# A change to a kernel

A Trainium2 kernel in raw Bass. Each change is traced through the code before it is run; then its result is given, and at the end why.

## The inputs

From the reference program:

~~~python
D_MODEL = 1024
BATCH = 1
SEQ = 512
DEPTH = 2
DEC_BATCH = 8
DEC_SEQ = 4
PAST_LEN = 2048
PAGE_SIZE = 128
HEAD_DIM = 64
A_HEADS = 4
B_HEADS = 6
C_HEADS = 6
A_W = A_HEADS * HEAD_DIM
B_W = B_HEADS * HEAD_DIM
C_W = C_HEADS * HEAD_DIM
MIX_W = A_W + B_W + C_W
CHUNK = 128
PATTERNS = ((128, 1), (512, 4), (2048, 16))
MAX_WINDOW = 2048
QBLK = 128
ROT_DIM = HEAD_DIM // 4
ROPE_THETA = 500000.0
CONV_W = 4
DELTA_CHUNK = 64
N_GROUPS = 4
EXP_PER_GROUP = 8
N_EXPERTS = N_GROUPS * EXP_PER_GROUP
TOP_K = 2
D_EXPERT = 256
MOE_TOKEN_BLOCK = 1024
EPS = 1e-6
PROJ_SIZES = (A_W, A_W, B_W, B_W, B_W, C_W, C_W, C_W, C_W, C_HEADS, C_HEADS)
PROJ_W = 2 * A_W + 3 * B_W + 4 * C_W + 2 * C_HEADS
kernel_name = 'hymba_gmlp_dilated_gdn_hmoe_step'
_drawn_inputs = setup_inputs
def setup_inputs(seed: int = 0) -> dict:
    key = jax.random.key(seed)
    ks = jax.random.split(key, 24)
    f32 = jnp.float32
    win_rows = min(MAX_WINDOW, PAST_LEN)
    def nrm(k, shape, scale):
        return jax.random.normal(k, shape, f32) * scale
    dt = jnp.exp(jax.random.uniform(ks[13], (DEPTH, C_HEADS), f32, math.log(1e-3), math.log(1e-1)))
    return {
        'x_prompt': nrm(ks[0], (BATCH, SEQ, D_MODEL), 1.0),
        'x_sample': nrm(ks[1], (DEC_BATCH, DEC_SEQ, D_MODEL), 1.0),
        'cache_win_k': nrm(ks[2], (DEPTH, DEC_BATCH, win_rows, B_HEADS, HEAD_DIM), 1.0),
        'cache_win_v': nrm(ks[3], (DEPTH, DEC_BATCH, win_rows, B_HEADS, HEAD_DIM), 1.0),
        'state_conv': nrm(ks[4], (DEPTH, DEC_BATCH, CONV_W - 1, 3 * C_W), 1.0),
        'state_delta': nrm(ks[5], (DEPTH, DEC_BATCH, C_HEADS, HEAD_DIM, HEAD_DIM), 0.1),
        'norm1_g': 1.0 + nrm(ks[6], (DEPTH, D_MODEL), 0.1),
        'w_in': nrm(ks[7], (DEPTH, D_MODEL, PROJ_W), D_MODEL ** -0.5),
        'a_vnorm_g': 1.0 + nrm(ks[8], (DEPTH, A_W), 0.1),
        'a_ws': nrm(ks[9], (DEPTH, A_HEADS, CHUNK, CHUNK), CHUNK ** -0.5),
        'a_bs': 1.0 + nrm(ks[10], (DEPTH, A_HEADS, CHUNK), 0.1),
        'c_conv_w': nrm(ks[11], (DEPTH, CONV_W, 3 * C_W), 0.5),
        'c_a_log': jnp.log(jax.random.uniform(ks[12], (DEPTH, C_HEADS), f32, 1.0, 16.0)),
        'c_dt_bias': dt + jnp.log(-jnp.expm1(-dt)),
        'c_norm_g': 1.0 + nrm(ks[14], (DEPTH, HEAD_DIM), 0.1),
        'w_out': nrm(ks[15], (DEPTH, MIX_W, D_MODEL), MIX_W ** -0.5),
        'norm2_g': 1.0 + nrm(ks[16], (DEPTH, D_MODEL), 0.1),
        'w_group': nrm(ks[17], (DEPTH, D_MODEL, N_GROUPS), D_MODEL ** -0.5),
        'w_router': nrm(ks[18], (DEPTH, D_MODEL, N_EXPERTS), D_MODEL ** -0.5),
        'w1': nrm(ks[19], (DEPTH, N_EXPERTS, D_MODEL, D_EXPERT), D_MODEL ** -0.5),
        'w3': nrm(ks[20], (DEPTH, N_EXPERTS, D_MODEL, D_EXPERT), D_MODEL ** -0.5),
        'w2': nrm(ks[21], (DEPTH, N_EXPERTS, D_EXPERT, D_MODEL), D_EXPERT ** -0.5),
        'final_g': 1.0 + nrm(ks[22], (D_MODEL,), 0.1),
    }
def setup_inputs(seed=0):
    import zlib
    import numpy as np
    out = dict(_drawn_inputs(seed))
    spreads = {}
    factors = {}
    for name, (base, spread) in spreads.items():
        noise = np.random.default_rng([zlib.crc32(name.encode()), seed]).standard_normal(out[name].shape)
        drawn = base * np.exp(spread * noise) if base else spread * noise
        out[name] = __import__('jax').numpy.asarray(drawn.astype(out[name].dtype))
    for name, factor in factors.items():
        out[name] = (out[name] * factor).astype(out[name].dtype)
    return out
~~~

## The kernel

This version passes the check below. Parts that the changes do not touch are left out, as marked.

~~~python
from contextlib import ExitStack
import numpy as np
import concourse.bass as bass
from concourse import mybir
F32 = mybir.dt.float32
U32 = mybir.dt.uint32
I32 = mybir.dt.int32
ALU = mybir.AluOpType
ACT = mybir.ActivationFunctionType
AX = mybir.AxisListType.X
DEPTH, D, SEQ, DB, DS, PAST = 2, 1024, 512, 8, 4, 2048
NP, KT = SEQ // 128, D // 128
NT = NP + 1
NS = DB * DS
NTOK = SEQ + NS
HD, AH, BH, CH = 64, 4, 6, 6
AW, BW, CW = AH * HD, BH * HD, CH * HD
# ... lines 18 to 21 left out
NE, NG, DE, CAP = 32, 4, 256, 64
EPS = 1e-6
NEG = -1e30
SCALE = HD ** -0.5
ROWS = [128] * NP + [NS]
# ... lines 27 to 29 left out
SLOT = 6144
WIN = 2048
NDIL = (WIN - 512) // 16
def constants():
# ... lines 34 to 95 left out
    at, parts, n = {}, [], 0
    for k, v in t.items():
        v = np.asarray(v, f)
        at[k] = (n, v.shape[0], v.shape[1])
        full = np.zeros((128, v.shape[1]), f)
        full[: v.shape[0]] = v
        parts.append(full)
# ... lines 103 to 108 stand in the diff
    if point not in SIDE_POINTS:
        return []
    n = len(SIDE_POINTS) * t + SIDE_POINTS.index(point)
    if t == NP - 1 and point == SIDE_POINTS[-1]:
        return list(range(n, NSIDE))
# ... lines 114 to 122 left out
def schedule():
# ... lines 124 to 182 left out
    for G in range(2):
        for b in range(4):
            for g in range(3):
                a += [("kd", G, b, g), ("kr", G, b, g)]
        v += [("sd", G), ("sr", G), ("sn", G)]
        v += [("pd", G), ("pr", G), ("pn", G)]
# ... lines 189 to 200 stand in the diff
    ctx = ExitStack()
    with ctx:
        def sb(name, cols, dt=F32, rows=128):
            return ctx.enter_context(nc.sbuf_tensor(name, [rows, cols], dt))
        NCONST = c_dram.shape[1]
        consts = sb("consts", NCONST)
        x = sb("x", NT * D)[:, :].rearrange("p (t d) -> p t d", t=NT)
# ... lines 208 to 215 left out
        idx_top, idx_sc, idx_ga = idx[:, 0:40], idx[:, 40:50], idx[:, 50:60]
        idx_cnt = idx[:, 60:61].bitcast(I32)
        hT = hT_raw[:, :].rearrange("p (k n) -> p k n", k=KT)
        proj = proj_raw[:, :].rearrange("p (t n) -> p t n", t=NT)
        qkv = qkv_raw[:, :].rearrange("p (t n) -> p t n", t=NT)
        def const(name):
            n, r, c = consts_at[name]
            return consts[0:r, n:n + c]
# ... lines 224 to 238 left out
        ssq, rstd = cut(NT), cut(NT)
# ... lines 240 to 295 left out
        h2 = cut(NT * D).rearrange("p (t d) -> p t d", t=NT)
# ... lines 297 to 301 left out
        w_route = qkv_raw[:, 3840:3840 + KT * 36].rearrange("p (k n) -> p k n", k=KT)
# ... lines 303 to 306 left out
        logit = cut(NT * 36).rearrange("p (t n) -> p t n", t=NT)
        glog = cut(NT * 8).rearrange("p (t n) -> p t n", t=NT)
        top = cut(NT * 8).rearrange("p (t n) -> p t n", t=NT)
        el, em, rk, m0, m1, msum = (cut(NT * NE).rearrange("p (t n) -> p t n", t=NT) for _ in range(6))
        over_gate = cut(NT * NE).rearrange("p (t n) -> p t n", t=NT)
        gi, ga, gb, e0, e1, r0, r1, o0, o1, p0, p1, w0, w1_, tq = (cut(NT) for _ in range(14))
        counts = cut(NE + 2)
# ... lines 314 to 317 left out
        psum = [ctx.enter_context(nc.psum_tensor(f"bank{i}", [128, 512], F32)) for i in range(8)]
# ... lines 319 to 327 left out
        pool_stored = lasting("pool_stored")
        scattered = lasting("scattered")
        gathered = [lasting(f"gathered{i}") for i in range(4)]
# ... lines 331 to 335 left out
        aside = lasting("aside")
# ... lines 337 to 346 left out
        vec_filled, vec_drained = signal("vec_filled"), signal("vec_drained")
# ... lines 348 to 350 left out
        squares_ready = signal("squares_ready")
        root_asked = signal("root_asked")
        root_ready = signal("root_ready")
        rows_ready = signal("rows_ready")
# ... lines 355 to 377 left out
        route_loaded = signal("route_loaded")
        route_asked, route_got = signal("route_asked"), signal("route_got")
        masks_ready = signal("masks_ready")
        index_ready = signal("index_ready")
# ... lines 382 to 392 left out
        V_AT = {k: i for i, k in enumerate(v_jobs)}
        assert len(A_AT) == len(a_jobs) and len(V_AT) == len(v_jobs)
        A0, V0 = len(a_jobs), len(v_jobs)
        STORES = 7
# ... lines 397 to 404 left out
        def mid(ap, n):
            return ap[:, None, :].broadcast_to([ap.shape[0], n, ap.shape[1]])
        def inner(ap, n):
            return ap[:, :, None].broadcast_to([ap.shape[0], ap.shape[1], n])
# ... lines 409 to 413 left out
        def win_cols(L, slot, at, c0, n):
            src = layer_of(w_in, L).rearrange("(p k) n -> p k n", k=KT)[:, :, c0:c0 + n]
            dst = ring[:, slot * SLOT + at:slot * SLOT + at + KT * n].rearrange("p (k n) -> p k n", k=KT)
# ... lines 417 to 461 left out
        def leave_layer(eng, L, clears=False):
# ... lines 463 to 488 left out
        def _(sp):
# ... lines 490 to 493 left out
            def used_up(n):
# ... lines 495 to 498 left out
                if n < 14:
                    G, m = (n - 6) // 4, (n - 6) % 4
                    if m < 2:
# ... lines 502 to 508 stand in the diff
                    sp.wait_ge(*used_up(n - 3))
                for dst, src in dmas:
                    sp.dma_start(dst, src).then_inc(slot_full[n % 3], 16)
            with sp.Fori(0, DEPTH) as L:
                lay = {k: layer_of(ins[k], L) for k in ("norm1_g", "norm2_g", "c_norm_g", "c_a_log", "c_dt_bias",
                                                        "state_conv", "c_conv_w", "a_bs", "w_in")}
                for dst, src in ((g1, lay["norm1_g"].rearrange("(p k) -> p k", k=KT)),
# ... lines 516 to 520 left out
                    sp.dma_start(dst, src).then_inc(params_loaded, 16)
# ... lines 522 to 579 left out
        def _(pool):
# ... lines 581 to 586 left out
            with pool.Fori(0, DEPTH) as L:
# ... lines 588 to 593 left out
                pool.dma_start(layer_of(outs["chunk_v_sample"], L).rearrange("b s c -> (b s) c"),
                               proj[0:NS, NP, AV:AV + AW]).then_inc(pool_stored, 16)
                pool.wait_ge(rope_done, 1)
                pool.wait_ge(z_ready, 2)
                for name, c in (("win_k", BK), ("win_v", BV)):
                    pool.dma_start(layer_of(outs[name + "_prompt"], L).rearrange("b (t p) h d -> p (b t) (h d)", p=128),
                                   proj[:, 0:NP, c:c + BW]).then_inc(pool_stored, 16)
                    pool.dma_start(layer_of(outs[name + "_sample"], L).rearrange("b s h d -> (b s) (h d)"),
                                   proj[0:NS, NP, c:c + BW]).then_inc(pool_stored, 16)
                pool.wait_ge(vec_drained, V_AT[("S", NP - 1, 1)] + 1)
                for hh in range(2):
                    pool.dma_start(layer_of(outs["delta_prompt"], L).rearrange("b (g h) k v -> h k (b g) v", h=2)[hh],
# ... lines 606 to 616 stand in the diff
                    pool.dma_start(rows_in[k], x_lists[bass.ds(e * CAP, CAP), :]).then_inc(rows_loaded[k], 16)
                def store_rows(e, k):
                    for c in range(2):
                        pool.dma_start(y_lists[bass.ds(e * CAP, CAP), 512 * c:512 * c + 512],
                                       rows_out[k][CAP * c:CAP * c + CAP, :]).then_inc(rows_stored[k], 16)
                for e in range(3):
                    load_rows(e, e)
                for e in range(2):
                    pool.wait_ge(vec_filled, V0 + 2 * e + 1)
                    load_rows(e + 3, e)
                with pool.Fori(0, (NE - 5) // 3) as i:
                    for k in range(3):
                        pool.wait_ge(vec_filled, i * 6 + (V0 + 2 * (k + 2) + 1))
                        pool.sem_inc(aside, 1)
                        load_rows(i * 3 + (5 + k), (k + 2) % 3)
                        pool.wait_ge(act_drained, i * 6 + (A0 + 2 * k + 2))
                        pool.sem_inc(aside, 1)
                        store_rows(i * 3 + k, k)
                for e in range(NE - 5, NE):
# ... lines 636 to 639 left out
                pool.sem_inc(aside, 1)
                for t in range(NT):
                    if t >= 2:
                        pool.wait_ge(got_used, t - 1)
# ... lines 644 to 650 stand in the diff
        @block.scalar
        def _(act):
            steps = [0]
            roots, asked = [0], [0]
            def get(label):
                act.wait_ge(act_filled, A_AT[label] + 1)
                return a_bank(A_AT[label])
            def root(ap):
                roots[0] += 1
                act.wait_ge(root_asked, roots[0])
                act.activation(ap, ap, ACT.Sqrt).then_inc(root_ready, 1)
# ... lines 662 to 668 left out
            with act.Fori(0, DEPTH) as L:
# ... lines 670 to 672 left out
                for i in range(NCT + 1):
                    if i < NCT:
# ... lines 675 to 679 left out
                        if i % 3 == 0:
                            bank = get(("convR", i // 3))
                            for q in range(4):
                                at = 384 * (i // 3) + 96 * q
# ... lines 684 to 734 left out
                def side(t, point):
                    for n in beside(t, point):
                        if n < 6:
                            name, g = ("bq", "bk")[n % 2], n // 2
                            dst = (qTb, kTb)[n % 2][g]
# ... lines 740 to 802 left out
                for G in range(2):
                    for q in range(12):
# ... lines 805 to 811 left out
                        if qq == 1:
                            root(o_ss)
                    act.wait_ge(sprob_asked, G + 1)
                    act.activation(sprob, sprob, ACT.Exp, bias=s_max[:, 4:5], accum_out=s_sum[:, 0:1]).then_inc(sprob_got, 1)
                for t in range(NT):
                    for h in range(2):
                        bank = get(("mixT", t, h))
# ... lines 819 to 835 stand in the diff
                def hidden_out(k, rnd):
                    act.wait_ge(act_filled, rnd * (2 * EUN) + (A0 + 2 * k + 1))
                    act.activation(hidT[k % 2], a_bank(A0 + 2 * k)[:, 0:128], ACT.Copy).then_inc(act_drained, 1)
# ... lines 839 to 874 left out
        def delta_tile(pe, L, t, job, after, tr, side):
# ... lines 876 to 968 left out
            if prompt:
                for ci, c in enumerate(chunks):
# ... lines 971 to 981 left out
                    for h in range(CH):
                        dst = bank[c:c + 64, 64 * h:64 * h + 64]
# ... lines 984 to 1013 left out
        def _(pe):
            def job(label):
                if label in A_AT:
                    n = A_AT[label]
                    if n >= 4:
                        pe.wait_ge(act_drained, n - 3)
                    return a_bank(n), act_filled
                n = V_AT[label]
                if n >= 4:
                    pe.wait_ge(vec_drained, n - 3)
                return v_bank(n), vec_filled
            def after(label):
                if label in A_AT:
                    pe.wait_ge(act_drained, A_AT[label] + 1)
                else:
                    pe.wait_ge(vec_drained, V_AT[label] + 1)
            def arrived(L, n):
                pe.wait_ge(slot_full[n % 3], L * SLOT_TOTAL[n % 3] + full_at[n])
                pe.sem_inc(aside, 1)
# ... lines 1033 to 1039 left out
            with pe.Fori(0, DEPTH) as L:
# ... lines 1041 to 1054 left out
                def sample_rows(bank, w):
                    n4 = w.shape[2] // 4
                    for k in range(KT):
                        for q in range(4):
                            mm = pe.matmul(bank[NS * q:NS * q + NS, 0:n4], hT[:, k, SEQ:NTOK], w[:, k, n4 * q:n4 * q + n4],
                                           start=k == 0, stop=k == KT - 1)
                    return mm
# ... lines 1062 to 1174 left out
                for G in range(2):
# ... lines 1176 to 1227 left out
                    for j in range(9):
                        for b in range(4):
                            dst = bank[32 * b:32 * b + 32, 0:BW]
# ... lines 1231 to 1238 left out
                    after(("ov", G))
                    bank, done = job(("oT", G))
                    for g in range(3):
                        mm = pe.matmul(bank[:, 16 * g:16 * g + 16], own[:, 128 * g:128 * g + 128], const("token16"), start=True, stop=True)
                    mm.then_inc(done, 1)
                pe.wait_ge(mix_ready, 1)
                for t in range(NT):
                    r = ROWS[t]
                    for h in range(2):
                        bank, done = job(("mixT", t, h))
                        for j, k in enumerate(mix_tiles(t, h)):
# ... lines 1250 to 1290 stand in the diff
                    pe.sem_inc(aside, 1)
                    bank = v_bank(V0 + 2 * k)
                    for c in range(KT):
                        mm = pe.transpose(bank[:, CAP * c:CAP * c + CAP], rows_in[k % 3][:, c::KT], ident[0:CAP, 0:CAP])
                    mm.then_inc(vec_filled, 1)
                def up(k, rnd):
# ... lines 1297 to 1299 left out
                    pe.wait_ge(vec_drained, rnd * (2 * EUN) + (V0 + 2 * k + 1))
                    pe.sem_inc(aside, 1)
# ... lines 1302 to 1372 left out
        def delta_prepare(dve, t, then):
# ... lines 1374 to 1380 left out
            gb = inner(decay[0:r, t, :], w)
# ... lines 1382 to 1384 left out
        def delta_norm(dve, t, then, inv_root):
# ... lines 1386 to 1395 left out
            ins = dve.tensor_tensor(z, z, o, ALU.mult)
# ... lines 1397 to 1400 left out
        def delta_vec(dve, t, then, get, kept, inv_root, side):
# ... lines 1402 to 1464 left out
            if prompt:
                copy(("qdT", t), KQ_[:, 0:CW])
                side(10)
                for ci in range(2):
# ... lines 1469 to 1476 left out
                    for hh in range(2):
                        p = slice(64 * hh, 64 * hh + 64)
                        ins = dve.tensor_tensor(hd(state[p, :])[:, hh::2, :], hd(Sg_[p, :])[:, hh::2, :], hd(bank[p, 0:CW])[:, hh::2, :], ALU.add)
                    kept(ins, ("S", t, ci))
                    side(12 + 2 * ci)
            else:
# ... lines 1483 to 1490 left out
                dve.tensor_tensor(N_[0:r, :], E_[0:r, :], KQ_[0:r, 0:CW], ALU.subtract).then_inc(delta_state, 1)
# ... lines 1492 to 1494 left out
                kept(dve.tensor_tensor(O_[0:r, :], O_[0:r, :], bank[0:r, 0:CW], ALU.add))
                for h in range(CH):
                    p = slice(64 * (h % 2), 64 * (h % 2) + 64)
                    dve.tensor_tensor(BIG_[0:r, :].rearrange("p (b v) -> p b v", b=DB), mid(N_[0:r, 64 * h:64 * h + 64], DB),
                                      inner(const("rowseq")[0:r, :], HD), ALU.mult).then_inc(expand_ready, 1)
                    s4 = S4_[p, 512 * (h // 2):512 * (h // 2) + 512]
                    s4v = s4.rearrange("p (b v) -> p b v", b=DB)
                    then(dve.tensor_tensor(s4v, s4v, inner(ex_cg[p, 12 + DB * h:12 + DB * h + DB], HD), ALU.mult))
# ... lines 1503 to 1571 stand in the diff
            def then(ins):
                steps[0] += 1
                ins.then_inc(vec_step, 1)
                dve.wait_ge(vec_step, steps[0])
            def get(label):
                dve.wait_ge(vec_filled, V_AT[label] + 1)
                return v_bank(V_AT[label])
            def kept(ins, label=None):
                ins.then_inc(vec_drained, 1)
                if label is not None:
                    dve.wait_ge(vec_drained, V_AT[label] + 1)
            def inv_root(ap):
                roots[0] += 1
                dve.reciprocal(ap, ap).then_inc(root_asked, 1)
                dve.wait_ge(root_ready, roots[0])
            def norm_scale():
                then(dve.tensor_scalar(rstd, ssq, 1.0 / D, EPS, ALU.mult, ALU.add))
                inv_root(rstd)
# ... lines 1590 to 1595 left out
            with dve.Fori(0, DEPTH) as L:
# ... lines 1597 to 1618 left out
                for i in range(NCT + 2):
                    if i < NCT:
# ... lines 1621 to 1625 left out
                        for j in range(1, 4):
                            ins = dve.scalar_tensor_tensor(a[:, 0:n], c[:, j:j + n], taps[:, i, 24 + j:25 + j], a[:, 0:n], ALU.mult, ALU.add)
# ... lines 1628 to 1673 left out
                for r, ts, n in groups:
                    v = proj[0:r, ts, AV:AV + AW]
                    then(dve.tensor_tensor(v, v, inner(ln_var[0:r, ts], AW), ALU.mult))
                    ins = dve.tensor_tensor(v, v, mid(v_gain[0:r, :], n), ALU.mult)
# ... lines 1678 to 1688 left out
                for t in range(NT):
# ... lines 1690 to 1692 left out
                    for h in range(AH):
                        u = proj[0:r, t, AU + 64 * h:AU + 64 * h + 64]
                        ins = dve.scalar_tensor_tensor(u, bank[0:r, 64 * h:64 * h + 64], bias[0:r, h:h + 1], u, ALU.add, ALU.mult)
                    kept(ins)
                dve.wait_ge(act_drained, A_AT[("B", NT - 1, 1)] + 1)
                for r, ts, n in groups:
                    for t in range(ts.start, ts.stop):
# ... lines 1700 to 1709 left out
                        ins = dve.tensor_tensor(x2, tt[2], tt[3], ALU.add)
# ... lines 1711 to 1739 left out
                for G in range(2):
# ... lines 1741 to 1754 left out
                    then(dve.tensor_reduce(s_max[:, 3:4], s_max[:, 0:3], AX, ALU.max))
                    dve.tensor_scalar(s_max[:, 4:5], s_max[:, 3:4], -1.0, None, ALU.mult).then_inc(sprob_asked, 1)
                    dve.wait_ge(sprob_got, G + 1)
                    then(dve.reciprocal(s_sum[:, 1:2], s_sum[:, 0:1]))
                    dve.tensor_scalar(sprob, sprob, s_sum[:, 1:2], None, ALU.mult).then_inc(sprob_ready, 1)
                    for name, dst, rr, cols in (("pd", spd, NDIL, 512), ("pr", spr, 128, 512), ("pn", spn, NS, 128)):
                        bank = get((name, G))
                        kept(dve.tensor_copy(dst[0:rr, 0:cols], bank[0:rr, 0:cols]))
                    bank = get(("ov", G))
                    kept(dve.tensor_tensor(hd(own), hd(bank[:, 0:BW]), inner(const("ownhead"), HD), ALU.mult))
                    bank = get(("oT", G))
# ... lines 1766 to 1793 stand in the diff
                    dve.tensor_tensor(rowsT[k % 2].rearrange("p (k n) -> p k n", k=KT),
                                      v_bank(V0 + 2 * k)[:, :].rearrange("p (k n) -> p k n", k=KT), inner(g2, CAP), ALU.mult).then_inc(vec_drained, 1)
                    dve.wait_ge(act_gated, rnd * EUN + (k + 1))
                    dve.tensor_tensor(hid[k % 2], gate_act[k % 2], v_bank(V0 + 2 * k + 1)[:, 128:256], ALU.mult).then_inc(vec_drained, 1)
                with dve.Fori(0, NE // EUN) as rnd:
                    for k in range(EUN):
                        expert(k, rnd)
                for k in range(NE - ELOOP):
                    expert(k, NE // EUN)
                per = ((NT + 1) // 2 * 16, NT // 2 * 16)
                for t in range(NT):
                    r = ROWS[t]
# ... lines 1806 to 1812 stand in the diff
                        elif t < NT - 1:
                            ins.then_inc(got_used, 1)
                        else:
                            ins.then_inc(moe_done, 1)
                dve.wait_ge(moe_done, 1)
                over = dve.value_load(idx_cnt[0:1, 0:1], min_val=0, max_val=NTOK)
                with dve.If(over > CAP):
                    dve.sem_inc(fb_added, 1)
                    with dve.Fori(0, NE) as e:
                        for f in range(2):
                            dve.wait_ge(fb_silu, e * 2 + (f + 1))
                            dve.tensor_tensor(fb_hid[:, f, 0:SEQ], fb_act[:, f, 0:SEQ], psum[2 * f + 1][:, :], ALU.mult)
                            dve.tensor_tensor(fb_hid[:, f, SEQ:NTOK], fb_act[:, f, SEQ:NTOK], psum[4 + f][:, 64:64 + NS],
                                              ALU.mult).then_inc(fb_prod, 1)
                        for t in range(NT):
                            r = ROWS[t]
# ... lines 1829 to 1835 stand in the diff
            dve.wait_ge(small_set, 2)
            dve.reciprocal(rstd, rstd).then_inc(fin_step, 1)
            dve.wait_ge(fin_step, 2)
            dve.wait_ge(fin_gain, 16)
            for t in range(NT):
                r = ROWS[t]
                dve.scalar_tensor_tensor(x[0:r, t, :], x[0:r, t, :], rstd[0:r, t:t + 1], g_final[0:r, :], ALU.mult, ALU.mult).then_inc(fin_row, 1)
# ... lines 1843 to 1845 left out
_OUT = [("y_prompt", (1, SEQ, D)), ("y_sample", (DB, DS, D)), ("win_k_prompt", (DEPTH, 1, SEQ, BH, HD)),
# ... lines 1847 to 1849 left out
def kernel(**inputs):
# ... lines 1851 to 1853 left out
    table, at = constants()
    arrays = {"in_" + k: np.ascontiguousarray(inputs[k]) for k in _IN}
    arrays["in_consts"] = table
    ins = {k[3:]: nc.dram_tensor(k, a.shape, F32, kind="ExternalInput").ap() for k, a in arrays.items()}
    outs = {k: nc.dram_tensor("out_" + k, shape, F32, kind="ExternalOutput").ap() for k, shape in _OUT}
    x_lists = nc.dram_tensor("x_lists", (NE * CAP + 2 * 128 * NT, D), F32, kind="Internal").ap()
# ... lines 1860 to 1863 left out
~~~

## The check

Each version is built for the chip and then run in the instruction-level simulator with its race detector on. The run must end, and the outputs must be finite and agree with the reference within bounds. A version can fail by a data race, a semaphore race, a deadlock, NaN or inf, wrong values, a read of memory that it has not written, or a refusal by the build. The simulator fills memory that was never written with NaN and refuses most reads of bytes that still belong to an earlier tile.

## Change 1, to the kernel above

~~~diff
--- before.py
+++ after.py
@@ -103,6 +103,10 @@
         n += v.shape[1]
     return np.ascontiguousarray(np.concatenate(parts, 1)), at
 STEPS = BH * NP
+OUT_ORDER = [NP] + list(range(NP))
+BATCHES = (slice(0, NT - 1), slice(NT - 1, NT))
+def place(t):
+    return OUT_ORDER.index(t)
 SIDE_POINTS = tuple(range(15))
 NSIDE = 6 + STEPS + 3
 def beside(t, point):
@@ -189,12 +193,15 @@
         v += [("ov", G), ("oT", G)]
     for t in range(NT):
         a += [("mixT", t, 0), ("mixT", t, 1)]
-    for c in range(2):
-        for t in range(NT):
-            v += [("out", c, t)]
-    for t in range(NT):
-        v += [("norm2", t, 0), ("norm2", t, 1)]
-    v += [("logit", 0), ("rank", 0)]
+    for i, t in enumerate(OUT_ORDER):
+        v += [("out", 0, t)]
+        if i < NT - 1:
+            v += [("out", 1, t)]
+        if i >= 1:
+            u = OUT_ORDER[i - 1]
+            v += [("norm2", u, 0), ("norm2", u, 1), ("logit", u)]
+        if i == NT - 1:
+            v += [("out", 1, t), ("rank", 0), ("norm2", t, 0), ("norm2", t, 1), ("logit", t), ("rank", 1)]
     return a, v
 def build(nc, ins, outs, consts_at, x_lists, y_lists):
     c_dram = ins["consts"]
@@ -502,7 +509,7 @@
                         return act_filled, A_AT[("kr", G, 2 * m + 1, 2)] + 1
                     return vec_filled, V_AT[("ov", G)] + 1
                 if n < 16:
-                    return vec_filled, V_AT[("out", n - 14, NT - 1)] + 1
+                    return vec_filled, V_AT[("out", n - 14, OUT_ORDER[-1])] + 1
                 return act_filled, A0 + 2 * (n - 16) + 2
             def stream(L, n, dmas):
                 if n >= 3 and n != 8:
@@ -606,11 +613,13 @@
                                    hd(state[64 * hh:64 * hh + 64, :])[:, hh::2, :]).then_inc(pool_stored, 16)
                 for i in range(3):
                     pool.wait_ge(rows_stored[i], 16)
-                for k in range(2):
-                    pool.wait_ge(index_ready, k + 1)
-                    for t in range(NT):
-                        pool.indirect_dma_start(x_lists[:, :], bass.IndirectOffsetOnAxis(idx_sc[0:ROWS[t], NT * k + t:NT * k + t + 1], 0),
-                                                h2[0:ROWS[t], t, :], None).then_inc(scattered, 16)
+                for g, ts in enumerate(BATCHES):
+                    for k in range(2):
+                        pool.wait_ge(index_ready, 2 * g + k + 1)
+                        for i in range(ts.start, ts.stop):
+                            t = OUT_ORDER[i]
+                            pool.indirect_dma_start(x_lists[:, :], bass.IndirectOffsetOnAxis(idx_sc[0:ROWS[t], NT * k + i:NT * k + i + 1], 0),
+                                                    h2[0:ROWS[t], t, :], None).then_inc(scattered, 16)
                 pool.wait_ge(scattered, (L + 1) * (32 * NT))
                 pool.sem_inc(aside, 1)
                 def load_rows(e, k):
@@ -644,7 +653,7 @@
                     for k in range(2):
                         j = (t % 2) * 2 + k
                         pool.indirect_dma_start(got[j][0:ROWS[t], :], None, y_lists[:, :],
-                                                bass.IndirectOffsetOnAxis(idx_ga[0:ROWS[t], NT * k + t:NT * k + t + 1], 0)).then_inc(gathered[j], 16)
+                                                bass.IndirectOffsetOnAxis(idx_ga[0:ROWS[t], NT * k + place(t):NT * k + place(t) + 1], 0)).then_inc(gathered[j], 16)
                 pool.wait_ge(pool_stored, (L + 1) * (16 * STORES))
                 pool.sem_inc(aside, 1)
                 leave_layer(pool, L, clears=True)
@@ -819,17 +828,22 @@
                         ks = mix_tiles(t, h)
                         act.activation(hT[:, ks[0]:ks[0] + len(ks), 128 * t:128 * t + ROWS[t]],
                                        bank[:, 0:len(ks) * ROWS[t]].rearrange("p (k n) -> p k n", k=len(ks)), ACT.Copy).then_inc(act_drained, 1)
-                for t in range(NT):
+                def route_exps(g):
+                    ts = BATCHES[g]
+                    act.wait_ge(route_asked, 2 * g + 1)
+                    act.activation(top[:, ts, 0:NG], top[:, ts, 0:NG], ACT.Exp).then_inc(route_got, 1)
+                    act.wait_ge(route_asked, 2 * g + 2)
+                    act.activation(p1[:, ts], p1[:, ts], ACT.Exp).then_inc(route_got, 1)
+                for i, t in enumerate(OUT_ORDER):
                     r = ROWS[t]
+                    if i == NT - 1:
+                        route_exps(0)
                     act.wait_ge(vec_drained, V_AT[("out", 1, t)] + 1)
-                    if t:
-                        act.wait_ge(squares_ready, t)
+                    if i:
+                        act.wait_ge(squares_ready, i)
                     act.activation(junk2[0:r], x[0:r, t, :], ACT.Square, accum_out=ssq[0:r, t:t + 1]).then_inc(squares_ready, 1)
-                root(rstd)
-                act.wait_ge(route_asked, 1)
-                act.activation(top[:, :, 0:NG], top[:, :, 0:NG], ACT.Exp).then_inc(route_got, 1)
-                act.wait_ge(route_asked, 2)
-                act.activation(p1, p1, ACT.Exp).then_inc(route_got, 1)
+                    root(rstd[:, t:t + 1])
+                route_exps(1)
                 def silu(k, rnd):
                     act.wait_ge(vec_filled, rnd * (2 * EUN) + (V0 + 2 * k + 2))
                     act.activation(gate_act[k % 2], v_bank(V0 + 2 * k + 1)[:, 0:128], ACT.Silu).then_inc(act_gated, 1)
@@ -1250,41 +1264,59 @@
                             mm = tr(bank[:, j * r:j * r + r], proj[0:r, t, MIXCOL[k]:MIXCOL[k] + 128])
                         mm.then_inc(done, 1)
                 after(("mixT", NT - 1, 1))
-                for c in range(2):
-                    arrived(L, 14 + c)
+                def projected(t, c):
                     w = ringv(14 + c, 0, 512)
-                    for t in range(NT):
-                        bank, done = job(("out", c, t))
-                        if t == NP:
-                            sample_rows(bank, w).then_inc(done, 1)
-                            continue
-                        for k in range(KT):
-                            mm = pe.matmul(bank[0:ROWS[t], :], hT[:, k, 128 * t:128 * t + ROWS[t]], w[:, k, :], start=k == 0, stop=k == KT - 1)
-                        mm.then_inc(done, 1)
-                for t in range(NT):
+                    bank, done = job(("out", c, t))
+                    if t == NP:
+                        sample_rows(bank, w).then_inc(done, 1)
+                        return
+                    for k in range(KT):
+                        mm = pe.matmul(bank[0:ROWS[t], :], hT[:, k, 128 * t:128 * t + ROWS[t]], w[:, k, :], start=k == 0, stop=k == KT - 1)
+                    mm.then_inc(done, 1)
+                def routed(i):
+                    t = OUT_ORDER[i]
                     r = ROWS[t]
-                    pe.wait_ge(rows_ready, NT + t + 1)
+                    pe.wait_ge(rows_ready, NT + i + 1)
                     for h in range(2):
                         bank, done = job(("norm2", t, h))
                         for k in range(4):
                             mm = tr(bank[:, k * r:k * r + r], h2[0:r, t, 4 * h + k::KT])
                         mm.then_inc(done, 1)
-                after(("norm2", NT - 1, 1))
-                pe.wait_ge(route_loaded, 32)
-                bank, done = job(("logit", 0))
-                for t in range(NT):
+                    after(("norm2", t, 1))
+                    if i == 0:
+                        pe.wait_ge(route_loaded, 32)
+                    bank, done = job(("logit", t))
                     for k in range(KT):
-                        mm = pe.matmul(bank[0:ROWS[t], 36 * t:36 * t + 36], hT[:, k, 128 * t:128 * t + ROWS[t]], w_route[:, k, :],
-                                       start=k == 0, stop=k == KT - 1)
-                mm.then_inc(done, 1)
-                pe.wait_ge(masks_ready, 1)
-                bank, done = job(("rank", 0))
-                for t in range(NT + 1):
-                    dst = bank[0:ROWS[t], 32 * t:32 * t + 32] if t < NT else bank[:, 160:192]
-                    for u in range(min(t + 1, NT)):
-                        m = const("before") if u == t else const("ones")
-                        mm = pe.matmul(dst, m[0:ROWS[u], 0:dst.shape[0]], msum[0:ROWS[u], u, :], start=u == 0, stop=u == min(t, NT - 1))
-                mm.then_inc(done, 1)
+                        mm = pe.matmul(bank[0:r, 0:36], hT[:, k, 128 * t:128 * t + r], w_route[:, k, :], start=k == 0, stop=k == KT - 1)
+                    mm.then_inc(done, 1)
+                def ranked(g):
+                    ts = BATCHES[g]
+                    pe.wait_ge(masks_ready, g + 1)
+                    bank, done = job(("rank", g))
+                    for i in range(ts.start, ts.stop):
+                        r = ROWS[OUT_ORDER[i]]
+                        dst = bank[0:r, 32 * i:32 * i + 32]
+                        for u in range(i + 1):
+                            ru = ROWS[OUT_ORDER[u]]
+                            m = const("before") if u == i else const("ones")
+                            mm = pe.matmul(dst, m[0:ru, 0:r], msum[0:ru, u, :], start=u == 0, stop=u == i)
+                    if g == len(BATCHES) - 1:
+                        for u in range(NT):
+                            ru = ROWS[OUT_ORDER[u]]
+                            mm = pe.matmul(bank[:, 160:192], const("ones")[0:ru, :], msum[0:ru, u, :], start=u == 0, stop=u == NT - 1)
+                    mm.then_inc(done, 1)
+                arrived(L, 14)
+                arrived(L, 15)
+                for i, t in enumerate(OUT_ORDER):
+                    projected(t, 0)
+                    if i < NT - 1:
+                        projected(t, 1)
+                    if i >= 1:
+                        routed(i - 1)
+                projected(OUT_ORDER[-1], 1)
+                ranked(0)
+                routed(NT - 1)
+                ranked(1)
                 def rows_across(k, rnd):
                     pe.wait_ge(rows_loaded[k % 3], L * (16 * per_buffer[k % 3]) + rnd * (16 * EUN // 3) + 16 * (k // 3 + 1))
                     pe.wait_ge(vec_drained, rnd * (2 * EUN) + (V0 + 2 * k - 3))
@@ -1503,69 +1535,75 @@
                     bank = get(("S4", h))
                     kept(dve.tensor_tensor(s4, s4, bank[p, :], ALU.add))
                 dve.wait_ge(vec_drained, V_AT[("S4", CH - 1)] + 1)
-        def route(dve, then, get, kept):
-            bank = get(("logit", 0))
-            then(dve.memset(logit, 0.0))
-            then(dve.memset(glog, -3e38))
-            dve.tensor_copy(logit[:, 0:NP, :], bank[:, 0:36 * NP].rearrange("p (t n) -> p t n", t=NP))
-            kept(dve.tensor_copy(logit[0:NS, NP, :], bank[0:NS, 36 * NP:36 * NT]), ("logit", 0))
-            then(dve.tensor_copy(glog[:, :, 0:NG], logit[:, :, 0:NG]))
+        def logit_out(dve, t, then, get, kept):
+            r, i = ROWS[t], place(t)
+            bank = get(("logit", t))
+            dve.tensor_copy(logit[0:r, i, :], bank[0:r, 0:36])
+            kept(dve.tensor_copy(glog[0:r, i, 0:NG], bank[0:r, 0:NG]))
+        def route_masks(dve, g, then):
+            ts = BATCHES[g]
+            n = ts.stop - ts.start
             def eight(src):
-                for t in range(NT):
+                for t in range(ts.start, ts.stop):
                     ins = dve.max(top[:, t, :], src[:, t, :])
                 then(ins)
-                for t in range(NT):
+                for t in range(ts.start, ts.stop):
                     ins = dve.max_index(idx_top[:, 8 * t:8 * t + 8], top[:, t, :], src[:, t, :])
                 then(ins)
             it = idx_top.rearrange("p (t n) -> p t n", t=NT)
             eight(glog)
-            dve.tensor_copy(gi, it[:, :, 0])
-            then(dve.tensor_copy(ga, top[:, :, 0]))
-            dve.tensor_tensor(top[:, :, 0:NG], logit[:, :, 0:NG], inner(ga, NG), ALU.subtract).then_inc(route_asked, 1)
-            then(dve.tensor_tensor(em, mid(const("group"), NT), inner(gi, NE), ALU.is_equal))
-            then(dve.tensor_tensor(el, logit[:, :, NG:36], em, ALU.mult))
-            then(dve.tensor_scalar(em, em, -NEG, NEG, ALU.mult, ALU.add))
-            then(dve.tensor_tensor(el, el, em, ALU.add))
-            dve.wait_ge(route_got, 1)
-            then(dve.tensor_reduce(ga, top[:, :, 0:NG], AX, ALU.add))
-            then(dve.reciprocal(ga, ga))
+            dve.tensor_copy(gi[:, ts], it[:, ts, 0])
+            then(dve.tensor_copy(ga[:, ts], top[:, ts, 0]))
+            dve.tensor_tensor(top[:, ts, 0:NG], logit[:, ts, 0:NG], inner(ga[:, ts], NG), ALU.subtract).then_inc(route_asked, 1)
+            then(dve.tensor_tensor(em[:, ts, :], mid(const("group"), n), inner(gi[:, ts], NE), ALU.is_equal))
+            then(dve.tensor_tensor(el[:, ts, :], logit[:, ts, NG:36], em[:, ts, :], ALU.mult))
+            then(dve.tensor_scalar(em[:, ts, :], em[:, ts, :], -NEG, NEG, ALU.mult, ALU.add))
+            then(dve.tensor_tensor(el[:, ts, :], el[:, ts, :], em[:, ts, :], ALU.add))
+            dve.wait_ge(route_got, 2 * g + 1)
+            then(dve.tensor_reduce(ga[:, ts], top[:, ts, 0:NG], AX, ALU.add))
+            then(dve.reciprocal(ga[:, ts], ga[:, ts]))
             eight(el)
-            dve.tensor_copy(e0, it[:, :, 0])
-            then(dve.tensor_copy(e1, it[:, :, 1]))
-            dve.tensor_tensor(p1, top[:, :, 1], top[:, :, 0], ALU.subtract).then_inc(route_asked, 1)
+            dve.tensor_copy(e0[:, ts], it[:, ts, 0])
+            then(dve.tensor_copy(e1[:, ts], it[:, ts, 1]))
+            dve.tensor_tensor(p1[:, ts], top[:, ts, 1], top[:, ts, 0], ALU.subtract).then_inc(route_asked, 1)
             for e, m in ((e0, m0), (e1, m1)):
-                then(dve.tensor_tensor(m, mid(const("expert"), NT), inner(e, NE), ALU.is_equal))
-            dve.tensor_tensor(msum, m0, m1, ALU.add).then_inc(masks_ready, 1)
-            dve.wait_ge(route_got, 2)
-            then(dve.tensor_scalar(p0, p1, 1.0, None, ALU.add))
-            then(dve.reciprocal(p0, p0))
-            then(dve.tensor_tensor(p0, p0, ga, ALU.mult))
-            then(dve.tensor_tensor(p1, p1, p0, ALU.mult))
-            bank = get(("rank", 0))
-            then(dve.memset(rk, 0.0))
-            dve.tensor_copy(rk[:, 0:NP, :], bank[:, 0:32 * NP].rearrange("p (t n) -> p t n", t=NP))
-            dve.tensor_copy(rk[0:NS, NP, :], bank[0:NS, 32 * NP:32 * NT])
-            kept(dve.tensor_reduce(counts[:, 0:1], bank[:, 160:192], AX, ALU.max), ("rank", 0))
-            then(dve.tensor_copy(idx_cnt, counts[:, 0:1]))
-            then(dve.memset(over_gate, 0.0))
+                then(dve.tensor_tensor(m[:, ts, :], mid(const("expert"), n), inner(e[:, ts], NE), ALU.is_equal))
+            dve.tensor_tensor(msum[:, ts, :], m0[:, ts, :], m1[:, ts, :], ALU.add).then_inc(masks_ready, 1)
+            dve.wait_ge(route_got, 2 * g + 2)
+            then(dve.tensor_scalar(p0[:, ts], p1[:, ts], 1.0, None, ALU.add))
+            then(dve.reciprocal(p0[:, ts], p0[:, ts]))
+            then(dve.tensor_tensor(p0[:, ts], p0[:, ts], ga[:, ts], ALU.mult))
+            then(dve.tensor_tensor(p1[:, ts], p1[:, ts], p0[:, ts], ALU.mult))
+        def route_rows(dve, g, then, get, kept):
+            ts = BATCHES[g]
+            bank = get(("rank", g))
+            for i in range(ts.start, ts.stop):
+                r = ROWS[OUT_ORDER[i]]
+                ins = dve.tensor_copy(rk[0:r, i, :], bank[0:r, 32 * i:32 * i + 32])
+            if g == len(BATCHES) - 1:
+                then(ins)
+                kept(dve.tensor_reduce(counts[:, 0:1], bank[:, 160:192], AX, ALU.max), ("rank", g))
+                then(dve.tensor_copy(idx_cnt, counts[:, 0:1]))
+            else:
+                kept(ins, ("rank", g))
             for k, (e, m, rr, oo, p, w) in enumerate(((e0, m0, r0, o0, p0, w0), (e1, m1, r1, o1, p1, w1_))):
-                then(dve.tensor_tensor(em, m, rk, ALU.mult))
-                then(dve.tensor_reduce(rr, em, AX, ALU.add))
+                e, rr, oo, p, w, gone, to, at = (b[:, ts] for b in (e, rr, oo, p, w, gb, tq, gi))
+                m, mm = m[:, ts, :], em[:, ts, :]
+                then(dve.tensor_tensor(mm, m, rk[:, ts, :], ALU.mult))
+                then(dve.tensor_reduce(rr, mm, AX, ALU.add))
                 then(dve.tensor_scalar(oo, rr, float(CAP), None, ALU.is_ge))
-                then(dve.tensor_tensor(gb, p, oo, ALU.mult))
-                then(dve.tensor_tensor(em, m, inner(gb, NE), ALU.mult))
-                then(dve.tensor_tensor(over_gate, over_gate, em, ALU.add))
-                then(dve.tensor_tensor(w, p, gb, ALU.subtract))
-                then(dve.tensor_scalar(tq, rr, float(CAP - 1), None, ALU.min))
-                then(dve.scalar_tensor_tensor(tq, e, float(CAP), tq, ALU.mult, ALU.add))
-                then(dve.tensor_copy(idx_ga[:, NT * k:NT * k + NT], tq))
-                then(dve.tensor_tensor(gi, const("spare")[:, NT * k:NT * k + NT], tq, ALU.subtract))
-                then(dve.tensor_tensor(gi, gi, oo, ALU.mult))
-                then(dve.tensor_tensor(tq, tq, gi, ALU.add))
-                ins = dve.tensor_copy(idx_sc[:, NT * k:NT * k + NT], tq)
-                ins.then_inc(index_ready, 1)
-                if k == 0:
-                    dve.wait_ge(index_ready, 1)
+                then(dve.tensor_scalar(to, rr, float(CAP - 1), None, ALU.min))
+                then(dve.scalar_tensor_tensor(to, e, float(CAP), to, ALU.mult, ALU.add))
+                then(dve.tensor_copy(idx_ga[:, NT * k + ts.start:NT * k + ts.stop], to))
+                then(dve.tensor_tensor(at, const("spare")[:, NT * k + ts.start:NT * k + ts.stop], to, ALU.subtract))
+                then(dve.tensor_tensor(at, at, oo, ALU.mult))
+                then(dve.tensor_tensor(to, to, at, ALU.add))
+                dve.tensor_copy(idx_sc[:, NT * k + ts.start:NT * k + ts.stop], to).then_inc(index_ready, 1)
+                then(dve.tensor_tensor(gone, p, oo, ALU.mult))
+                then(dve.tensor_tensor(mm, m, inner(gone, NE), ALU.mult))
+                then(dve.tensor_tensor(over_gate[:, ts, :], over_gate[:, ts, :], mm, ALU.add))
+                then(dve.tensor_tensor(w, p, gone, ALU.subtract))
+                dve.wait_ge(index_ready, 2 * g + k + 1)
         @block.vector
         def _(dve):
             steps, roots, asks = [0], [0], [0]
@@ -1766,28 +1804,51 @@
                     kept(dve.tensor_copy(o4T[:, :, 16 * G:16 * G + 16], bank[:, 0:48].rearrange("p (g n) -> p g n", g=3)))
                 dve.wait_ge(vec_drained, V_AT[("oT", 1)] + 1)
                 dve.tensor_copy(hT[:, 2:5, SEQ:NTOK], o4T).then_inc(mix_ready, 1)
-                for c in range(2):
-                    for t in range(NT):
-                        bank = get(("out", c, t))
-                        if t == NP:
-                            for q in range(4):
-                                xs = x[0:NS, NP, 512 * c + 128 * q:512 * c + 128 * q + 128]
-                                ins = dve.tensor_tensor(xs, xs, bank[NS * q:NS * q + NS, 0:128], ALU.add)
-                            kept(ins)
-                            continue
-                        xs = x[0:ROWS[t], t, 512 * c:512 * c + 512]
-                        kept(dve.tensor_tensor(xs, xs, bank[0:ROWS[t], :], ALU.add))
-                dve.wait_ge(squares_ready, NT)
-                norm_scale()
-                dve.wait_ge(pool_stored, (L + 1) * (16 * STORES))
-                dve.sem_inc(aside, 1)
-                for t in range(NT):
+                dve.memset(logit, 0.0)
+                dve.memset(glog, -3e38)
+                dve.memset(rk, 0.0)
+                then(dve.memset(over_gate, 0.0))
+                def added(t, c):
+                    bank = get(("out", c, t))
+                    if t == NP:
+                        for q in range(4):
+                            xs = x[0:NS, NP, 512 * c + 128 * q:512 * c + 128 * q + 128]
+                            ins = dve.tensor_tensor(xs, xs, bank[NS * q:NS * q + NS, 0:128], ALU.add)
+                        kept(ins)
+                        return
+                    xs = x[0:ROWS[t], t, 512 * c:512 * c + 512]
+                    kept(dve.tensor_tensor(xs, xs, bank[0:ROWS[t], :], ALU.add))
+                def scaled(i):
+                    t = OUT_ORDER[i]
                     r = ROWS[t]
+                    one = rstd[:, t:t + 1]
+                    dve.wait_ge(squares_ready, i + 1)
+                    then(dve.tensor_scalar(one, ssq[:, t:t + 1], 1.0 / D, EPS, ALU.mult, ALU.add))
+                    inv_root(one)
+                    if i == 0:
+                        dve.wait_ge(pool_stored, (L + 1) * (16 * STORES))
+                        dve.sem_inc(aside, 1)
                     dve.tensor_scalar(h2[0:r, t, :], x[0:r, t, :], rstd[0:r, t:t + 1], None, ALU.mult).then_inc(rows_ready, 1)
-                for t in range(NT):
+                def gained2(t):
                     for h in range(2):
                         gained(("norm2", t, h), t, h, g2)
-                route(dve, then, get, kept)
+                    logit_out(dve, t, then, get, kept)
+                for i, t in enumerate(OUT_ORDER):
+                    added(t, 0)
+                    if i < NT - 1:
+                        added(t, 1)
+                        scaled(i)
+                    if i >= 1:
+                        gained2(OUT_ORDER[i - 1])
+                dve.wait_ge(vec_drained, V_AT[("logit", OUT_ORDER[NT - 2])] + 1)
+                route_masks(dve, 0, then)
+                added(OUT_ORDER[-1], 1)
+                scaled(NT - 1)
+                route_rows(dve, 0, then, get, kept)
+                gained2(OUT_ORDER[-1])
+                dve.wait_ge(vec_drained, V_AT[("logit", OUT_ORDER[NT - 1])] + 1)
+                route_masks(dve, 1, then)
+                route_rows(dve, 1, then, get, kept)
                 def expert(k, rnd):
                     jobs = rnd * (2 * EUN)
                     dve.wait_ge(vec_filled, jobs + (V0 + 2 * k + 1))
@@ -1806,7 +1867,7 @@
                     for k in range(2):
                         j = (t % 2) * 2 + k
                         dve.wait_ge(gathered[j], L * per[t % 2] + 16 * (t // 2 + 1))
-                        w = (w0, w1_)[k][0:r, t:t + 1]
+                        w = (w0, w1_)[k][0:r, place(t):place(t) + 1]
                         ins = dve.scalar_tensor_tensor(x[0:r, t, :], got[j][0:r, :], w, x[0:r, t, :], ALU.mult, ALU.add)
                         if k == 0:
                             then(ins)
@@ -1829,7 +1890,7 @@
                             dve.wait_ge(fb_down, e * NT + (t + 1))
                             for c in range(2):
                                 xs = x[0:r, t, 512 * c:512 * c + 512]
-                                ins = dve.scalar_tensor_tensor(xs, psum[6 + c][0:r, :], over_gate[0:r, t, bass.ds(e, 1)], xs, ALU.mult, ALU.add)
+                                ins = dve.scalar_tensor_tensor(xs, psum[6 + c][0:r, :], over_gate[0:r, place(t), bass.ds(e, 1)], xs, ALU.mult, ALU.add)
                             ins.then_inc(fb_added, 1)
                 leave_layer(dve, L)
             dve.tensor_scalar(rstd, ssq, 1.0 / D, EPS, ALU.mult, ALU.add).then_inc(small_set, 1)
~~~

### Trace

1. Hunks, in order.
 - `OUT_ORDER = [4,0,1,2,3]`, `BATCHES = (0:4, 4:5)`, `place(t)`.
 - `schedule()`: vector jobs interleaved per tile, with `("logit", t)` and ranks 0 and 1.
 - SP `used_up`: label `OUT_ORDER[-1]`, tile 3.
 - Pool: scatters in two batches on `index_ready` 1..4; gathers indexed by `place(t)`.
 - ACT: `route_exps(g)`, one `root` per tile, squares in the new order.
 - PE: `projected`, `routed`, `ranked`.
 - DVE helpers: `route` split into `logit_out`, `route_masks`, `route_rows`, working on column slices.
 - DVE body: four early memsets, then `added`, `scaled`, `gained2`.
 - Combine and fallback: `w0`, `w1_` and `over_gate` indexed by place.

2. Do the three job orders agree? The schedule for i=0 is out(0,4), out(1,4). For i=1 it is out(0,0), out(1,0), norm2(4,0), norm2(4,1), logit 4. For i=4 it is out(0,3), norm2(2,·), logit 2, out(1,3), rank 0, norm2(3,·), logit 3, rank 1. PE at i=4 runs `projected(3,0)`, `routed(3)` for tile 2, `projected(3,1)`, `ranked(0)`, `routed(4)`, `ranked(1)`. DVE runs `added(3,0)`, `gained2(2)`, masks 0, `added(3,1)`, `scaled(4)`, rows 0, `gained2(3)`, masks 1, rows 1. All three agree, so each `vec_filled` target names the intended bank.

3. Can the engines wait in a circle? ACT at i=4 runs `route_exps(0)` before waiting for out(1,3). DVE issues both `route_asked` increments inside masks 0, before `added(3,1)`. `route_got` 1 and 2 return without out(1,3). PE issues out(1,3) before `wait_ge(masks_ready, 1)`, and `job` needs only the drain four jobs back. `routed(4)` wants `rows_ready` NT+5, given by `scaled(4)`, which precedes `route_rows(0)`. Group 1 uses `route_asked` 3 and 4, `route_got` 3 and 4, `masks_ready` 2. No cycle appears.

4. Are the per-tile roots ordered? `scaled(i)` waits `squares_ready` i+1, writes one `rstd` column, waits through `then`, and `inv_root` raises `root_asked`. ACT takes the same number of roots, five, in the same order; each side counts in its own `roots[0]`. The square for i+1 needs out(1, next) drained, which DVE performs after the previous root has returned. The handshake closes.

5. Does PE still read `hT` columns that `gained2` overwrites? `gained` rewrites tile t's columns after norm2(t), and PE issues norm2(t) after both projections of t have been drained into `x`: `rows_ready` follows `scaled`, which follows out(1,t). `w_route` is guarded by `route_loaded` at i=0. SP frees slots after out(c,3), the last projection of each column half. These close.

6. Are place indices consistent? `msum`, `rk`, `w0`, `over_gate`, `idx_sc` and `idx_ga` are written by place. Pool reads `NT * k + i` for the scatter and `place(t)` for the gather; the combine reads `place(t)`. `ranked(1)` covers u=0..4 with the right row counts, and the totals go to columns 160:192, clear of 32*4+32=160. `rank` starts and stops each group in turn within a bank, on disjoint columns. This closes.

7. Who writes `logit`, `glog`, `rk`, `over_gate` before their reads? The memsets run right after `mix_ready`, and the `then` on the last waits for it. They now precede the `pool_stored` wait and run while PE transposes `proj` for mixT. Whether `cut` places these buffers in bytes still being read then depends on lines 239 to 306, which are left out. No race can be shown.

8. What do the padding rows hold? Previously `glog` was filled with -3e38 and then `then(dve.tensor_copy(glog[:, :, 0:NG], logit[:, :, 0:NG]))` copied all 128 rows, so rows 32..127 of the sample tile held 0 in the four group columns. Now `kept(dve.tensor_copy(glog[0:r, i, 0:NG], bank[0:r, 0:NG]))` writes only r rows. For t=4, r=32 and place 0. Rows 32..127 of place 0 keep -3e38 in all eight columns, while `logit` there is 0 from its memset.

9. Does that matter in masks 0? `ts` is 0:4, so place 0 is included, with all 128 partitions. `eight(glog)` gives `top[:, 0, 0]` = -3e38 in rows 32..127; `ga` becomes -3e38. Then `dve.tensor_tensor(top[:, ts, 0:NG], logit[:, ts, 0:NG], inner(ga[:, ts], NG), ALU.subtract)` gives 0 + 3e38 = 3e38, still below the fp32 maximum. Next, `act.activation(top[:, ts, 0:NG], top[:, ts, 0:NG], ACT.Exp)` evaluates exp(3e38), which overflows to +inf, in 96 rows times 4 columns. The old code evaluated exp(0)=1 in those cells.

10. Does a later line screen it? `tensor_reduce` sums four infinities to inf, stored in `ga`; `reciprocal` makes 0. The padding rows have `el` 0 within the chosen group, so `p1`=exp(0)=1, `p0`=0.5, and `p0*ga`=0. All later values there are finite, and scatters, ranks and combines use only `ROWS[4]`=32 rows. The infinity therefore does not reach the outputs, but it is written to `top` and then to `ga` on the way. Group 1 holds tile 3 with 128 rows and is clean.

11. Remaining places: `route_rows` uses `gi` and `gb` as scratch by column slice after `e0`, `e1` and `ga` are settled, and closes each k with `index_ready`. `idx_cnt` is written only in group 1, after `counts`, under `then`. Operands stay SBUF or PSUM on DVE and ACT, with no PSUM on Pool.

12. Weighing: ordering and indexing hold on the printed lines. The aliasing of the early memsets stays open and cannot be decided. The infinity in `top` at place 0 is certain in the first layer whatever the schedule or data, since it comes from two memset constants. A check that rejects inf on the way should stop at that Exp; only a check of outputs alone would let it through. The forecast is a non-finite value in the routing exponent.

Verdict before the run: it produces NaN or inf (chance of passing: 14 in 100).

### Result

The version produced NaN or inf.

~~~text
NonfiniteError: dt.float32@qkv_raw_set+732:[[5760, 128], [8, 4], [1, 4]]_acted has 384 nonfinite elements, 18.75%
~~~

## Trying a fix

Steps 8 and 9 found it: 96 padding rows times four group columns at place 0 are the message's 384 elements, 18.75% of 128 × 4 × 4, in the result of `route_exps(0)`. Those rows need zero in the group columns and -3e38 only in the remaining four.

~~~diff
--- before.py
+++ after.py
@@ -1806,5 +1806,6 @@
                 dve.tensor_copy(hT[:, 2:5, SEQ:NTOK], o4T).then_inc(mix_ready, 1)
                 dve.memset(logit, 0.0)
-                dve.memset(glog, -3e38)
+                dve.memset(glog[:, :, 0:NG], 0.0)
+                dve.memset(glog[:, :, NG:8], -3e38)
                 dve.memset(rk, 0.0)
                 then(dve.memset(over_gate, 0.0))
~~~

The padding maximum becomes 0, so the exponent reads 0 - 0 and gives 1, and `ga` stays finite. The two memsets touch disjoint columns, and the `then` on `over_gate` precedes every `logit_out`, so no step count moves. The strided memsets cover the bytes already filled. What remains is a second fault that the stop hid, in the batched ranks, scatters or gathers. The printed waits and place indices look sound, which favours a pass. Chance of passing: 83 in 100.

The patched version passed the check.

The pass confirms that zeros in the group columns of the padding rows remove the stop, and it shows no second fault behind it in the simulator; the patched version was not run on a chip. The patch cures the overflow at its source: the Exp now receives 0 in those rows. Its two fills write disjoint columns, so it adds one memset, no wait and no step, and gives up no part of the change. The printed lines show no other place to mend.

## Why change 1 failed

The rule is the check's: the simulator rejects a nonfinite element that the activation writes, even in rows that no output uses. Before the change, the copy of `logit[:, :, 0:NG]` into `glog` covered all partitions and so replaced the sentinel in the padding rows with 0.

On a chip (not run) the code shows no harm: scatters, gathers, `ranked`, the combine and the fallback all take only `0:ROWS[t]` rows.

The trace in hindsight. The forecast was right. Steps 8 and 9 decided it and hold. Step 7 left open whether the early memsets overwrite bytes still being read, because the `cut` layout is left out; the patched version keeps those memsets in the same place and passed, which settles that doubt for the simulator's check, though not for the chip. Step 7 is inexact in one point: of lines 239 to 306 it calls left out, lines 239, 296 and 302 are printed, though they do not show where `cut` places the buffers. Step 5 rests on `gained`, whose body is not printed. Step 10's path after the Exp was not run with infinities, since the simulator stopped there.

To carry over. When a full-tile copy becomes a copy of live rows only, trace what the padding rows now hold through every later full-partition operation, especially a sentinel fill that is subtracted and fed to an exponential.
